# A change to a kernel

A Trainium2 kernel in raw Bass. Each change is traced through the code before it is run; then its result is given, and at the end why.

## The inputs

From the reference program:

~~~python
D_MODEL = 1024
BATCH = 1
SEQ = 512
DEPTH = 1
DEC_BATCH = 8
DEC_SEQ = 1
PAST_LEN = 2048
PAGE_SIZE = 128
HEAD_DIM = 64
N_HEADS = 8
N_KV_HEADS = 2
GROUP = N_HEADS // N_KV_HEADS
ATTN_WIDTH = N_HEADS * HEAD_DIM
KV_WIDTH = N_KV_HEADS * HEAD_DIM
POOL_WIDTH = D_MODEL - ATTN_WIDTH
POOL_WINDOWS = (2, 4, 8, 16)
POOL_GROUP = POOL_WIDTH // len(POOL_WINDOWS)
POOL_BUF = max(POOL_WINDOWS) - 1
IN_WIDTH = ATTN_WIDTH + 2 * KV_WIDTH + POOL_WIDTH
WINDOW = 128
ATTN_BLOCK = 128
N_BUCKETS = 32
MAX_EXACT = 16
REL_MAX_DIST = 128
N_EXPERTS = 32
TOP_K = 4
D_FF = D_MODEL
SWIGLU_LIMIT = 7.0
SWIGLU_ALPHA = 1.702
MOE_BLOCK = 128
EPS = 1e-6
NEG_INF = -1e30
kernel_name = "hybrid_swa_pool_moe_adaln_step"
_drawn_inputs = setup_inputs
def setup_inputs(seed: int = 0) -> dict:
    key = jax.random.key(seed)
    ks = jax.random.split(key, 26)
    def nrm(k, shape, scale):
        return jax.random.normal(k, shape, jnp.float32) * scale
    W_BUF = min(WINDOW, PAST_LEN)
    D = D_MODEL
    return {
        'x_prompt': nrm(ks[0], (BATCH, SEQ, D), 1.0),
        'x_sample': nrm(ks[1], (DEC_BATCH, DEC_SEQ, D), 1.0),
        'cache_k': nrm(ks[2], (DEPTH, DEC_BATCH, W_BUF, N_KV_HEADS, HEAD_DIM), 1.0),
        'cache_v': nrm(ks[3], (DEPTH, DEC_BATCH, W_BUF, N_KV_HEADS, HEAD_DIM), 1.0),
        'state_pool': nrm(ks[4], (DEPTH, DEC_BATCH, POOL_BUF, POOL_WIDTH), 1.0),
        'c_prompt': nrm(ks[5], (BATCH, D), 1.0),
        'c_sample': nrm(ks[6], (DEC_BATCH, D), 1.0),
        'rel_bias': nrm(ks[7], (N_BUCKETS, N_HEADS), 0.5),
        'norm_mix': 1.0 + nrm(ks[8], (DEPTH, D), 0.1),
        'w_ada': nrm(ks[9], (DEPTH, D, 6 * D), D ** -0.5),
        'b_ada': nrm(ks[10], (DEPTH, 6 * D), 0.02),
        'w_in': nrm(ks[11], (DEPTH, D, IN_WIDTH), D ** -0.5),
        'q_norm': 1.0 + nrm(ks[12], (DEPTH, HEAD_DIM), 0.1),
        'k_norm': 1.0 + nrm(ks[13], (DEPTH, HEAD_DIM), 0.1),
        'sinks': nrm(ks[14], (DEPTH, N_HEADS), 1.0),
        'w_pool': nrm(ks[15], (DEPTH, len(POOL_WINDOWS), POOL_GROUP, POOL_GROUP), POOL_GROUP ** -0.5),
        'pool_scale': 0.5 + nrm(ks[16], (DEPTH, POOL_WIDTH), 0.1),
        'w_out': nrm(ks[17], (DEPTH, D, D), D ** -0.5),
        'norm_ffn': 1.0 + nrm(ks[18], (DEPTH, D), 0.1),
        'w_router': nrm(ks[19], (DEPTH, D, N_EXPERTS), D ** -0.5),
        'b_router': nrm(ks[20], (DEPTH, N_EXPERTS), 0.01),
        'w1': nrm(ks[21], (DEPTH, N_EXPERTS, D, 2 * D_FF), D ** -0.5),
        'b1': nrm(ks[22], (DEPTH, N_EXPERTS, 2 * D_FF), 0.01),
        'w2': nrm(ks[23], (DEPTH, N_EXPERTS, D_FF, D), D_FF ** -0.5),
        'b2': nrm(ks[24], (DEPTH, N_EXPERTS, D), 0.01),
    }
def setup_inputs(seed=0):
    import zlib
    import numpy as np
    out = dict(_drawn_inputs(seed))
    spreads = {}
    factors = {'b1': 8.0, 'b2': 8.0}
    for name, (base, spread) in spreads.items():
        noise = np.random.default_rng([zlib.crc32(name.encode()), seed]).standard_normal(out[name].shape)
        drawn = base * np.exp(spread * noise) if base else spread * noise
        out[name] = __import__('jax').numpy.asarray(drawn.astype(out[name].dtype))
    for name, factor in factors.items():
        out[name] = (out[name] * factor).astype(out[name].dtype)
    return out
~~~

## The kernel

This version passes the check below. Parts that the changes do not touch are left out, as marked.

~~~python
from contextlib import ExitStack
import numpy as np
import concourse.bass as bass
from concourse import mybir
from concourse.alu_op_type import AluOpType as ALU
ACT = mybir.ActivationFunctionType
AX_X = mybir.AxisListType.X
F32, F32R, BF16, I32, U32 = (mybir.dt.float32, mybir.dt.float32r, mybir.dt.bfloat16, mybir.dt.int32,
                             mybir.dt.uint32)
P = 128
D = 1024
SEQ, NS = 512, 8
# ... lines 13 to 73 left out
    total, at = [0] * RING, {}
    for unit in LOADS:
        total[SLOT[unit]] += 16 * unit_dmas(*unit)
        at[unit] = total[SLOT[unit]]
# ... lines 78 to 85 left out
def build(nc, i, o):
    m = Record()
    m.i, m.o = i, o
    with ExitStack() as ctx:
# ... lines 90 to 96 left out
        def at(name, shape, dt, offset):
            return nc.alloc_sbuf_tensor_at(name, shape, dt, offset=offset)
# ... lines 99 to 137 left out
        def ot(name, shape, dt=F32):
            t = at(name, shape, dt, over[0])
            over[0] += (int(np.prod(shape[1:])) * size[dt] + 31) // 32 * 32
            assert over[0] <= kept_end
            return t
        raw0 = (kept_end + 63) // 64 * 64
        SLOT_B = 2048 * 4
        m.raw = at("raw", [P, RING, 2048], F32, raw0)
        wproj0 = raw0 + 7 * SLOT_B
        m.w_in = at("w_in_sb", [P, KC, IN_W], F32, wproj0)
        m.w_out = at("w_out_sb", [P, KC, D], F32, wproj0)
        m.Kc = at("Kc", [P, NS, P], F32, raw0 + 6 * SLOT_B)
        m.relrep = at("relrep", [NE + 1, NH, P], F32, raw0 + 6 * SLOT_B)
        m.Vc = at("Vc", [P, NS, P], F32, raw0 + 6 * SLOT_B + 4096)
        H0 = raw0 + UNITS * SLOT_B
        s3 = raw0 + 3 * SLOT_B
        m.w_pool = at("w_pool_sb", [P, 4, P], F32, s3)
        m.sp = at("sp", [NS * BUF, PW], F32, s3 + 2048)
        m.spT = at("spT", [P, 4, NS, BUF], F32, s3 + 4096)
        m.oh_line = at("oh_line_sb", [NE + 1, 3 * P], F32, s3 + 6144)
        m.vrow = at("vrow", [12, P], F32, s3 + 7680)
        m.line = at("line", [P, NH, LINE], F32, raw0 + 4 * SLOT_B)
        m.bada = at("bada", [9, D], F32, raw0 + 4 * SLOT_B + 12288)
        m.crow = at("crow", [9, D], F32, raw0 + 4 * SLOT_B + 12288)
        m.ada_more = [at(f"ada_more{n}", [P, 2048], F32, H0 + place) for n, place in enumerate((81216, 89600, 41216))]
        m.xs = at("xs", [P, TT, D], F32, H0)
        m.hT = at("hT", [P, KC, TOK], F32, H0 + 20480)
        m.mixT = at("mixT", [P, KC, TOK], F32, H0 + 20480)
        m.zero = at("zero", [P, D], F32, H0 + 37120)
        m.qT = at("qT", [P, 4, TOK], F32, H0 + 37120)
        m.kT = at("kT", [P, NKV, TOK], F32, H0 + 45440)
        m.vt = at("vt", [P, TT, KVW], F32, H0 + 49600)
        m.U = at("U", [P, 4, BUF + SEQ], F32, H0 + 52160)
        m.Us = at("Us", [P, 4, NS], F32, H0 + 60608)
        m.xn = at("xn", [P, 2, D], F32, H0 + 60736)
        m.bias = at("bias", [P, NH, 2 * P], F32, H0 + 60736)
        m.gm_s = at("gm_s", [NS, D], F32, H0 + 60736)
        m.g2_s = at("g2_s", [NS, D], F32, H0 + 64832)
        m.bb = at("bb", [NE, 3 * D], F32, H0 + 68928)
        m.bb_lo = at("bb_lo", [NE, 3 * D], F32R, H0 + 68928)
        m.Pb = at("Pb", [P, NH, 2 * P], F32, H0 + 68928)
        m.zs = at("zs", [NS, 768], F32, H0 + 68928)
        m.KcT = at("KcT", [P, NS, P], F32, H0 + 68928)
        m.h2 = at("h2", [P, 2, D], F32, H0 + 68928)
        m.PT = at("PT", [P, 2, 512], F32, H0 + 77120)
        m.sT = at("sT", [P, 64], F32, H0 + 77120)
        m.P64 = at("P64", [64, P], F32, H0 + 77376)
        m.PTs = at("PTs", [P, 64], F32, H0 + 77888)
        m.attn = at("attn", [P, NH * HD], F32, H0 + 81216)
        m.sq = at("sq", [P, 640], F32, H0 + 83264)
        m.qn = at("qn", [P, 512], F32, H0 + 85824)
        m.kd = at("kd", [P, NKV, 2, HD], F32, H0 + 87872)
        m.la = at("la", [P, BUF + SEQ], F32, H0 + 83264)
        m.lb = at("lb", [P, BUF + SEQ], F32, H0 + 85376)
        m.dT = at("dT", [P, SEQ], F32, H0 + 87488)
        m.s2_s = at("s2_s", [NS, D], F32, H0 + 83264)
        m.bb_hi = at("bb_hi", [NE, 3 * D], F32R, H0 + 89600)
        m.gm_bc = at("gm_bc", [P, D], F32, H0 + 89600)
# ... lines 196 to 201 stand in the diff
        m.w_router = at("w_router_sb", [P, KC, NE], F32, H0 + 87488)
        m.oh_s = at("oh_s_sb", [NE + 1, P + 1], F32, H0 + 105984)
        m.relb = at("relb", [NE + 1, NH], F32, H0 + 106528)
        m.rel64 = at("rel64", [NE + 1, NS, NH], F32, H0 + 106560)
        m.kn = at("kn", [P, 2, KVW], F32, H0 + 105984)
        m.h2T = at("h2T", [P, KC, P], F32, H0 + 37120)
        m.junk = at("junk", [P, D], F32, H0 + 41216)
        r0 = H0 + 55936
        r_at = [r0]
        def rt(name, shape, dt=F32):
            t = at(name, shape, dt, r_at[0])
            r_at[0] += (int(np.prod(shape[1:])) * size[dt] + 31) // 32 * 32
            return t
        m.ones_b = rt("ones_b", [P, P], BF16)
        m.tri = rt("tri", [P, P], BF16)
        m.iota_e = rt("iota_e", [P, NE])
        m.tok_no = rt("tok_no", [P, TT])
        m.v8 = rt("v8", [P, TT, 8])
        m.i8 = rt("i8", [P, TT, 8], U32)
        m.idx = rt("idx", [P, TT, TOPK])
        m.ohk = rt("ohk", [P, TT, TOPK, NE])
        m.mask = rt("mask", [P, TT, NE], BF16)
        m.ge = rt("ge", [P, TT, NE])
        m.gmax = rt("gmax", [P, TT])
        m.spare = rt("spare", [P, 1])
        m.gsum = rt("gsum", [P, TT])
        assert r_at[0] <= H0 + 60736, r_at[0] - H0
        e_at = [raw0 + RING * SLOT_B]
        def et(name, shape, dt=F32):
            t = at(name, shape, dt, e_at[0])
            e_at[0] += (int(np.prod(shape[1:])) * size[dt] + 31) // 32 * 32
            return t
        m.rawr = [at(f"rawr{n}", [P, 2048], F32R, raw0 + n * SLOT_B) for n in range(RING)]
        m.hi = et("hi", [P, HI, 1024], F32R)
        m.xg = (et("xg_even", [P, 2, D]), et("xg_odd", [P, 1, D]))
        m.ost = et("ost", [P, D])
        m.bt = et("bt", [12, BIAS_BUFS, 512], F32R)
        e_at[0] = max(e_at[0], H0 + 45696)
        m.sel = et("sel_sb", [12, 9, P], F32R)
        m.sel_row = et("sel_row", [12, 6], F32R)
        m.rows = et("rows_sb", [P, N_ROWS])
        m.offs = et("offs_sb", [P, 3])
        assert e_at[0] <= r0
        x0 = e_at[0]
        m.xTh = (et("xTh_even", [P, 2 * KC, P], F32R), et("xTh_odd", [P, KC, P], F32R))
        m.xTl = (et("xTl_even", [P, 2 * KC, P], F32R), et("xTl_odd", [P, KC, P], F32R))
        m.xT = (at("xT_even", [P, KC, P], F32, x0), at("xT_odd", [P, KC, P], F32, x0 + 2 * KC * P * 4))
        m.gu = et("gu", [P, 4, 512])
        aT0 = e_at[0]
        hi0, xTl0, aTl0 = raw0 + RING * SLOT_B, x0 + 3 * KC * P * 4, aT0 + 2 * KC * P * 4
        m.early = {(1, 1 + n): at(f"early{n}", [P, 2048], F32, place)
                   for n, place in enumerate((aTl0, xTl0, hi0 + SLOT_B, hi0))}
        m.aTh = et("aTh", [P, 2 * KC, P], F32R)
        m.aTl = et("aTl", [P, 2 * KC, P], F32R)
        m.aT = at("aT", [P, KC, P], F32, aT0)
        m.oh = et("oh", [P, TT, 2 * P], BF16)
        assert e_at[0] <= nc.sbuf_usable_end, e_at[0] - nc.sbuf_usable_end
        m.pcol = ot("pcol", [P, 4, TT])
# ... lines 260 to 297 left out
def head(nc, m):
# ... lines 299 to 304 left out
    s.bada_in = signal("bada_in")
    s.nf_in = signal("nf_in")
    s.mt_tr = signal("mt_tr")
# ... lines 308 to 317 left out
    s.bb_in = signal("bb_in")
# ... lines 319 to 346 left out
    s.bb_hi_done = signal("bb_hi_done")
# ... lines 348 to 399 left out
    s.mr_ready = signal("mr_ready")
# ... lines 401 to 405 left out
    s.vector_step = signal("vector_step")
# ... lines 407 to 424 left out
    s.ur_tr = signal("ur_tr")
    s.ur_ready = signal("ur_ready")
    s.ulast_out = signal("ulast_out")
    x_in = [signal(f"x_in{t}") for t in range(TT)]
    ada_in = [signal(f"ada_in{n}") for n in range(ADA_SLOTS + ADA_MORE)]
    h2_free = [signal(f"h2_free{n}") for n in range(2)]
    w1, w2 = i["w1"][0], i["w2"][0]
    out_k, out_v, out_u = o["new_k_prompt"][0, 0], o["new_v_prompt"][0, 0], o["new_pool_prompt"][0, 0]
    sk, sv, su = o["new_k_sample"][0], o["new_v_sample"][0], o["new_pool_sample"][0]
    ck, cv = i["cache_k"][0], i["cache_v"][0]
    ADA = 24
    CHUNKS = ADA // 2
    WHOLE = 8
    def ada_place(n):
        late = ADA_SLOTS + ADA_MORE
        return n if n < late else (n - late) % ADA_SLOTS
    def ada_unit(n):
        a = ada_place(n)
        return m.raw[:, a, :] if a < ADA_SLOTS else m.ada_more[a - ADA_SLOTS][:]
    def ada_landed(n):
        return 16 * (1 + sum(ada_place(k) == ada_place(n) for k in range(n)))
    ada_bank = [bank[2 + c % 2] if c < 4 else bank[2] for c in range(CHUNKS)]
    def tok(t):
        return slice(t * P, t * P + ROWS[t])
    def load_unit(sp, e, p, u):
        if (p, u) in EARLY:
            raw, landed = m.early[p, u][:], m.early_in
        else:
            raw, landed = m.raw[:, SLOT[p, u], :], m.raw_in[SLOT[p, u]]
        if u >= W1_UNITS:
            f = 2 * (u - W1_UNITS)
            src = w2[ds(e), f * P:(f + 2) * P, :].rearrange("e (k p) n -> p (e k) n", k=2)
            sp.dma_start(raw.rearrange("p (k n) -> p k n", k=2), src).then_inc(landed, 16)
        elif ORDER[p] == "A":
            j = u // 4
            for kk in range(2):
                k = 2 * (u % 4) + kk
                src = w1[ds(e), k * P:(k + 1) * P, :].rearrange("e p (h c) -> p (e h) c", h=2)
                sp.dma_start(raw[:, kk * D:(kk + 1) * D].rearrange("p (h c) -> p h c", h=2),
                             src[:, :, j * 512:(j + 1) * 512]).then_inc(landed, 16)
        else:
            src = w1[ds(e), u * P:(u + 1) * P, :].rearrange("e p n -> p (e n)")
            sp.dma_start(raw, src).then_inc(landed, 16)
    m.load_unit = load_unit
    with nc.Block() as block:
        @block.sync
        def _(sp):
            sp.dma_start(m.crow[0:NS, :], i["c_sample"]).then_inc(s.c_in, 16)
            sp.dma_start(m.crow[NS:NS + 1, :], i["c_prompt"]).then_inc(s.c_in, 16)
            def load_x(t):
                src = i["x_prompt"][0, tok(t), :] if t < TP else i["x_sample"].rearrange("b t d -> (b t) d")
                sp.dma_start(m.xs[0:ROWS[t], t, :], src).then_inc(x_in[t], 16)
            def load_ada(n):
                c, half = n // 2, n % 2
                earlier = [k for k in range(n) if ada_place(k) == ada_place(n)]
                if earlier:
                    sp.wait_ge(s.ada_used, earlier[-1] + 1)
                src = i["w_ada"][0, half * 512:(half + 1) * 512, c * 512:(c + 1) * 512]
# ... lines 483 to 489 stand in the diff
                sp.wait_ge(s.mr_ready, c + 1)
                if c > 4:
                    sp.wait_ge(s.mod_out, 16 * (c - 4))
                sp.dma_start(m.modd[k, :, half * 512:half * 512 + 512], m.mrow[:, c % 2, :]).then_inc(s.mod_out, 16)
            for t in range(TT):
                load_ada(t)
                load_x(t)
# ... lines 497 to 510 stand in the diff
                    sp.wait_ge(s.mr_ready, n // 2 - 1)
                    load_bada(n // 4)
                if n in (12, 14, 16, 18):
                    if n == 12:
                        sp.wait_ge(s.z_ready, TT)
                        sp.wait_ge(s.u_ready, 4)
                    k = n - 12
                    sp.dma_start(m.w_out[:, k:k + 2, :],
                                 i["w_out"][0, k * P:(k + 2) * P, :].rearrange("(k p) n -> p k n", p=P)
                                 ).then_inc(s.wout_in, 16)
                if n >= 14 and n % 2 == 0:
                    store_mod(n // 2 - 3)
            sp.wait_ge(s.bb_out, 32)
            sp.wait_ge(s.mod_out, 32)
            def load_bc(k, dst):
                sp.dma_start(dst[:], m.modd[k, NS:NS + 1, :].to_broadcast([P, D])).then_inc(s.bc_in, 16)
            sp.wait_ge(s.ada_used, ADA)
            load_bc(0, m.gm_bc)
            store_mod(9)
            store_mod(10)
            sp.wait_ge(s.mod_out, 16 * 7)
            load_bc(2, m.g2_bc)
            load_bc(1, m.s2_bc)
            store_mod(11)
            for u in range(ADA_SLOTS):
                load_unit(sp, 0, 0, u)
            sp.wait_ge(s.pms_ready, 1)
            sp.wait_ge(s.dTs_ready, 4)
            sp.wait_ge(s.bias64_tr, 1)
            load_unit(sp, 0, 0, 3)
            sp.wait_ge(s.skew_out, 16)
            sp.wait_ge(s.mr_ready, CHUNKS)
            load_unit(sp, 0, 0, 4)
            load_unit(sp, 0, 0, 5)
            sp.wait_ge(s.s_pv, 1)
            load_unit(sp, 0, 0, 6)
            load_unit(sp, 0, 0, UNITS - 1)
            sp.wait_ge(s.ur_ready, 1)
            sp.dma_start(out_u, m.ulast[:]).then_inc(s.ulast_out, 16)
            def store_rows(t):
                n = TURN.index(t)
                sp.wait_ge(s.h2_ready, n + 1)
                sp.dma_start(m.h2d[tok(t), :], m.h2[0:ROWS[t], n % 2, :]).then_inc(h2_free[n % 2], 16)
                sp.dma_start(y_rows(o, t), m.xs[0:ROWS[t], t, :]).then_inc(m.x1_out, 16)
            for t in TURN[:3]:
                store_rows(t)
            sp.wait_ge(s.xo_ready, TT)
            for u in range(7, UNITS - 1):
                load_unit(sp, 0, 0, u)
            sp.wait_ge(m.x1_out, 3 * 16)
            load_unit(sp, 1, 1, 0)
            sp.wait_ge(s.h2_ready, TT)
            load_unit(sp, 1, *EARLY[0])
            sp.wait_ge(s.ulast_out, 16)
            sp.wait_ge(h2_free[0], 3 * 16)
            sp.wait_ge(h2_free[1], 2 * 16)
        @block.gpsimd
        def _(gp):
# ... lines 569 to 574 left out
            for dst, src in ((m.relb[0:NE, :], i["rel_bias"]),
                             (m.rel64[0:NE], i["rel_bias"].unsqueeze(1).to_broadcast([NE, NS, NH])),
                             (m.rel64[NE:NE + 1], i["sinks"].unsqueeze(1).to_broadcast([1, NS, NH])),
                             (m.oh_line[:], i["oh_line"]), (m.oh_s[:], i["oh_s"]),
                             (m.sinks_bc[:], i["sinks"].to_broadcast([P, NH])),
                             (m.qn_bc[:], i["q_norm"].to_broadcast([P, HD])),
                             (m.kn_bc[:], i["k_norm"].to_broadcast([P, HD])),
                             (m.br_bc[:], i["b_router"].to_broadcast([P, NE])),
                             (m.rec[:].rearrange("p g c -> p (g c)"),
                              i["rec"].rearrange("g c -> (g c)").unsqueeze(0).to_broadcast([P, 4 * (BUF + 1)])),
# ... lines 585 to 620 left out
            gp.dma_start(m.nf[:], i["norm_ffn"].to_broadcast([9, D])).then_inc(s.nf_in, 16)
# ... lines 622 to 635 left out
            for g, w in enumerate(WINDOWS):
# ... lines 637 to 639 left out
                while step < w:
# ... lines 641 to 646 left out
                    gp.tensor_tensor(dst[:, lo_:], src[:, lo_:], src[:, lo_ - step:BUF + SEQ - step],
                                     ALU.add).then_inc(s.pool_step, 1)
# ... lines 649 to 682 left out
            gp.tensor_copy(m.found[:, :, :, 0], m.tok_no[:].unsqueeze(1).to_broadcast([P, NE, TT])
# ... lines 684 to 686 left out
            gp.dma_start(m.rows[:], i["rows"].to_broadcast([P, N_ROWS])).then_inc(s.rows_in, 16)
            gp.dma_start(m.offs[:], i["offs"]).then_inc(s.rows_in, 16)
            gp.wait_ge(s.mod_out, 8 * 16)
            gp.wait_ge(s.sc_used, 4 * TP)
            gp.wait_ge(s.pm_ready, 4)
            for v, dst in ((0, m.gm_s), (2, m.g2_s), (1, m.s2_s)):
                gp.dma_start(dst[:], m.modd[v, 0:NS, :]).then_inc(s.bcs_in, 16)
            gp.dma_start(m.w_router[:], i["w_router"][0].rearrange("(k p) n -> p k n", p=P)).then_inc(s.wr_in, 16)
            gates = [n]
            def gate_step(ins):
                ins.then_inc(s.pool_step, 1)
                gates[0] += 1
                gp.wait_ge(s.pool_step, gates[0])
            for n, t in enumerate(TURN[:3]):
                R = ROWS[t]
                gp.wait_ge(s.mask_ready, n + 1)
                gp.wait_ge(s.recip_ready, n + 1)
                ge = m.ge[0:R, t, :]
                g1, g2, g3 = (m.found[0:R, :, t, 2 + a] for a in range(3))
                gate_step(gp.tensor_tensor(ge, ge, m.mask[0:R, t, :], ALU.mult))
                gate_step(gp.tensor_tensor(ge, ge, m.gsum[0:R, t:t + 1].to_broadcast([R, NE]), ALU.mult))
                gate_step(gp.tensor_copy(g1, ge))
                gate_step(gp.tensor_tensor(ge, ge, g1, ALU.subtract))
                gate_step(gp.tensor_copy(g2, ge))
                gate_step(gp.tensor_tensor(ge, ge, g2, ALU.subtract))
                gate_step(gp.tensor_copy(g3, ge))
            gp.wait_ge(s.rows_in, 64)
            gp.wait_ge(s.zero_out, TT * 16)
            gp.wait_ge(s.bb_out, 32)
        @block.scalar
        def _(act):
            for r, name, n in ((0, "norm_mix", 8), (8, "pool_scale", 4)):
                act.dma_start(m.vrow[r:r + n, :], i[name][0].rearrange("(a b) -> a b", b=P)).then_inc(s.vecs_in, 16)
            act.wait_ge(s.c_in, 32)
            nc.scalar.activation(m.crow[:], m.crow[:], ACT.Silu).then_inc(s.c_act, 1)
            def norm_x(t):
                R = ROWS[t]
                act.wait_ge(x_in[t], 16)
                if t >= 2:
                    act.wait_ge(s.x_tr, 2 * t - 2)
                if t:
                    act.wait_ge(s.xn_ready, t)
                nc.scalar.activation(m.xn[0:R, t % 2, :], m.xs[0:R, t, :], ACT.Square,
                                     accum_out=m.ssq[0:R, t:t + 1]).then_inc(s.ssq_ready, 1)
                act.wait_ge(s.ssq_ready, t + 1)
                act.wait_ge(s.eps_ready, 1)
                nc.scalar.activation(m.rstd[0:R, t:t + 1], m.ssq[0:R, t:t + 1], ACT.Sqrt, scale=1.0 / D,
                                     bias=m.eps[0:R, :]).then_inc(s.rms_ready, 1)
                act.wait_ge(s.rstd_ready, t + 1)
                nc.scalar.activation(m.xn[0:R, t % 2, :], m.xs[0:R, t, :], ACT.Copy,
                                     scale=m.rstd[0:R, t:t + 1]).then_inc(s.xn_ready, 1)
            def take_x(t):
                act.wait_ge(s.x_tr, 2 * t + 1)
                R = ROWS[t]
                nc.scalar.copy(m.hT[:, 0:4, tok(t)],
                               bank[0][:].rearrange("p (k n) -> p k n", k=4)[:, :, 0:R]).then_inc(s.xT_act, 1)
            for t in range(TT):
                norm_x(t)
                if t:
# ... lines 746 to 751 stand in the diff
                act.wait_ge(s.qk_tr, t + 1)
                if not t:
                    act.wait_ge(s.zero_out, TT * 16)
                nc.scalar.copy(m.qT[:, :, tok(t)],
                               bank[0][:].rearrange("p (k n) -> p k n", k=4)[:, :, 0:ROWS[t]]).then_inc(s.qT_ready, 1)
            def take_sample_rows():
                act.wait_ge(s.bb_out, 32)
                for g, c0, c1, dst in ((0, 0, 320, m.zs[:, 0:320]), (1, 0, 320, m.zs[:, 320:640]),
                                       (2, 0, 128, m.zs[:, 640:768])):
                    nc.scalar.copy(dst, bank[3][32 * g:32 * g + NS, c0:c1]).then_inc(s.zs_ready, 1)
                nc.scalar.copy(m.uslast[:, 0:192], bank[3][64:64 + NS, 128:320]).then_inc(s.us_rows, 1)
                nc.scalar.copy(m.uslast[:, 192:512], bank[3][96:96 + NS, 0:320]).then_inc(s.us_rows, 1)
                act.wait_ge(s.zs_ready, 3)
            for t in range(TT):
                R, zq, zk = ROWS[t], bank[4 + 2 * (t % 2)], bank[5 + 2 * (t % 2)]
                act.wait_ge(s.z_ready, t + 1)
                if t == TP:
                    take_sample_rows()
                    zq, zk = m.zs[:, 0:512], m.zs[:, 512:768]
                if t:
                    act.wait_ge(s.hss_ready, t)
                nc.scalar.activation(m.sq[0:R, 0:512], zq[0:R, :], ACT.Square).then_inc(s.sq_ready, 1)
                nc.scalar.activation(m.sq[0:R, 512:640], zk[0:R, 0:KVW], ACT.Square).then_inc(s.sq_ready, 1)
                nc.scalar.copy(m.vt[0:R, t, :], zk[0:R, KVW:2 * KVW]).then_inc(s.vt_ready, 1)
                act.wait_ge(s.hss_ready, t + 1)
                if t:
                    act.wait_ge(s.qk_ready, t)
                nc.scalar.activation(m.hrs[0:R, :], m.hss[0:R, :], ACT.Sqrt, scale=1.0 / HD,
                                     bias=m.eps[0:R, :]).then_inc(s.hrms_ready, 1)
                if t:
                    take_qT(t - 1)
            take_qT(TP)
            for g in range(4):
                act.wait_ge(s.u_ready, g + 1)
                if not g:
                    act.wait_ge(s.pad_ready, 3)
                nc.scalar.copy(m.U[:, g, BUF:], bank[4 + g][:]).then_inc(s.U_ready, 1)
            def exps(t):
                act.wait_ge(s.sm_ready, t + 1)
                if t:
                    act.wait_ge(s.o_ready, t)
                c0 = 0 if t else P
                for h in range(NH):
                    e = nc.scalar.activation(m.Pb[:, h, c0:], m.Pb[:, h, c0:], ACT.Exp, bias=m.negm[:, h:h + 1],
                                             accum_out=m.den[:, h:h + 1])
                    if h % 2:
                        e.then_inc(s.p_ready, 1)
                nc.scalar.activation(m.esink[:], m.esink[:], ACT.Exp).then_inc(s.e_ready, 1)
            def take_PT(t, pairs):
                for j in pairs:
                    act.wait_ge(s.pt_tr, 4 * t + j + 1)
                    if 4 * t + j >= 2:
                        act.wait_ge(s.pv_done, 4 * t + j - 1)
                    if t:
                        nc.scalar.copy(m.PT[:, j % 2, :], bank[j % 2][:]).then_inc(s.pt_ev, 1)
                    else:
                        nc.scalar.copy(m.PT[:, j % 2, :].rearrange("p (a b n) -> p a b n", a=2, b=2)[:, :, 1, :],
# ... lines 809 to 843 left out
                        act.wait_ge(s.rt_ready, n)
                    nc.scalar.copy(m.h2T[:, 4 * half:4 * half + 4, 0:ROWS[t]],
                                   bank[half][:].rearrange("p (k n) -> p k n", k=4)[:, :, 0:ROWS[t]]
                                   ).then_inc(s.h2T_ready, 1)
            def store_rows(t):
                n = TURN.index(t)
                act.wait_ge(s.h2_ready, n + 1)
                act.dma_start(m.h2d[tok(t), :], m.h2[0:ROWS[t], n % 2, :]).then_inc(h2_free[n % 2], 16)
                act.dma_start(y_rows(o, t), m.xs[0:ROWS[t], t, :]).then_inc(m.x1_last, 16)
            def gate_exps(t):
                R = ROWS[t]
                act.wait_ge(s.gate_in, TURN.index(t) + 1)
                nc.scalar.activation(m.ge[0:R, t, :], m.logits[0:R, t, :], ACT.Exp, bias=m.gmax[0:R, t:t + 1])
                nc.scalar.activation(m.v8[0:R, t, 0:TOPK], m.v8[0:R, t, 0:TOPK], ACT.Exp, bias=m.gmax[0:R, t:t + 1],
                                     accum_out=m.gsum[0:R, t:t + 1]).then_inc(s.gate_exp, 1)
            warmed = [0]
            def table(function):
                if warmed[0]:
                    act.wait_ge(s.warm, warmed[0])
                warmed[0] += 1
                nc.scalar.activation(m.spare[:], m.eps[:], function).then_inc(s.warm, 1)
            squares(0)
            act.wait_ge(s.s_step, 2)
            nc.scalar.activation(m.P64[:], m.P64[:], ACT.Exp, bias=m.s64[:, 1:2],
                                 accum_out=m.s64[:, 2:3]).then_inc(s.s_exp, 1)
            act.wait_ge(s.s_step, 3)
            nc.scalar.activation(m.s64[:, 3:4], m.s64[:, 3:4], ACT.Exp).then_inc(s.s_exp, 1)
            table(ACT.Sqrt)
            take_h2T(0)
            squares(1)
            take_h2T(1)
            squares(2)
            squares(TP)
            store_rows(TP)
            take_h2T(2)
            table(ACT.Exp)
            gate_exps(0)
            gate_exps(1)
            gate_exps(2)
            table(ACT.Sqrt)
            take_h2T(TP)
            squares(3)
            store_rows(3)
            take_h2T(3)
            table(ACT.Exp)
            gate_exps(TP)
            gate_exps(3)
        @block.vector
        def _(v):
            steps = [0]
            def step(ins):
                ins.then_inc(s.vector_step, 1)
                steps[0] += 1
                v.wait_ge(s.vector_step, steps[0])
            v.memset(m.eps[:], EPS).then_inc(s.eps_ready, 1)
            v.wait_ge(s.vecs_tr, 1)
            v.tensor_copy(m.vecsT[:], bank[7][:, 0:12]).then_inc(s.vecs_ready, 1)
            v.wait_ge(s.c_tr, 1)
# ... lines 902 to 915 stand in the diff
                                            ALU.add)
                if c in (8, 9):
                    step(added)
                    v.wait_ge(s.nf_in, 16)
                    added = v.scalar_tensor_tensor(m.mrow[:, c % 2, :], m.mrow[:, c % 2, :], 1.0,
                                                   m.nf[:, c % 2 * 512:c % 2 * 512 + 512], ALU.add, ALU.mult)
                added.then_inc(s.mr_ready, 1)
            for t in range(TT):
                R = ROWS[t]
                v.wait_ge(s.rms_ready, t + 1)
                v.reciprocal(m.rstd[0:R, t:t + 1], m.rstd[0:R, t:t + 1]).then_inc(s.rstd_ready, 1)
                if t:
                    v.wait_ge(s.x_tr, 2 * t)
                    v.tensor_copy(m.hT[:, 4:8, tok(t - 1)],
                                  bank[1][:].rearrange("p (k n) -> p k n", k=4)).then_inc(s.xT_dve, 1)
                if t in (2, TP):
                    mod_row(t // 2 - 1)
            v.wait_ge(s.x_tr, 2 * TT)
            v.tensor_copy(m.hT[:, 4:8, tok(TP)],
                          bank[1][:].rearrange("p (k n) -> p k n", k=4)[:, :, 0:NS]).then_inc(s.xT_dve, 1)
            v.wait_ge(s.small_in, 12 * 16)
            v.wait_ge(s.pad_ready, 2)
            v.tensor_copy(m.relrep[:], m.relb[:].unsqueeze(2).to_broadcast([NE + 1, NH, P])).then_inc(s.rel_ready, 1)
            mod_row(2)
            mod_row(3)
            v.wait_ge(s.mt_tr, 4)
            v.tensor_copy(m.modT[:].rearrange("p c n -> p (c n)"), bank[7][:, 0:144]).then_inc(s.modT_ready, 1)
            v.wait_ge(s.modT_ready, 1)
            v.wait_ge(s.vecs_ready, 1)
            step(v.scalar_tensor_tensor(m.g1T[:], m.modT[:, 8:16, :], 1.0,
                                        m.vecsT[:, 0:8].unsqueeze(2).to_broadcast([P, 8, 9]), ALU.add, ALU.mult))
            v.wait_ge(s.xT_act, TT)
            v.wait_ge(s.xT_dve, TT)
            for k in range(KC):
                v.tensor_scalar(m.hT[:, k, 0:SEQ], m.hT[:, k, 0:SEQ], m.g1T[:, k, 8:9], m.modT[:, k, 8:9],
                                ALU.mult, ALU.add).then_inc(s.h_ready, 1)
                if k % 2:
                    for h in (k - 1, k):
                        v.wait_ge(s.line_tr, h + 1)
                        v.tensor_copy(m.line[:, h, :], bank[6 + h % 2][:, 0:LINE]).then_inc(s.line_ready, 1)
            step(v.tensor_tensor(m.hT[:, :, SEQ:TOK], m.hT[:, :, SEQ:TOK], m.g1T[:, :, 0:NS], ALU.mult))
            v.tensor_tensor(m.hT[:, :, SEQ:TOK], m.hT[:, :, SEQ:TOK], m.modT[:, 0:8, 0:NS],
                            ALU.add).then_inc(s.h_ready, 1)
            v.wait_ge(s.bias64_tr, 1)
            v.tensor_copy(m.bias64[:], bank[6][0:64, 0:P + 1]).then_inc(s.bias64_ready, 1)
            v.wait_ge(s.bb_hi_done, 1)
            v.tensor_tensor(m.bb_lo[:], m.bb[:], m.bb_hi[:].bitcast(F32), ALU.subtract).then_inc(s.bb_lo_done, 1)
            def take_kT(t):
                v.wait_ge(s.qk_tr, t + 1)
                v.tensor_copy(m.kT[:, :, tok(t)], bank[1][:, 0:2 * P].rearrange("p (k n) -> p k n", k=2)
                              [:, :, 0:ROWS[t]]).then_inc(s.kT_ready, 1)
            for t in range(TT):
                R, zq, zk = ROWS[t], bank[4 + 2 * (t % 2)], bank[5 + 2 * (t % 2)]
                if t == TP:
                    zq, zk = m.zs[:, 0:512], m.zs[:, 512:768]
                v.wait_ge(s.sq_ready, 2 * t + 2)
                if t:
                    v.wait_ge(s.hrs_ready, t)
                v.tensor_reduce(m.hss[0:R, :], m.sq[0:R, :].rearrange("p (h d) -> p h d", d=HD), AX_X,
                                ALU.add).then_inc(s.hss_ready, 1)
# ... lines 976 to 980 left out
                v.tensor_tensor(m.qn[0:R, :].rearrange("p (h d) -> p h d", d=HD),
                                zq[0:R, :].rearrange("p (h d) -> p h d", d=HD),
                                m.hrs[0:R, 0:NH].unsqueeze(2).to_broadcast([R, NH, HD]), ALU.mult)
                keys = m.kn[0:R, t // TP, :].rearrange("p (g d) -> p g d", d=HD)
                v.tensor_tensor(keys, zk[0:R, 0:KVW].rearrange("p (g d) -> p g d", d=HD),
                                m.hrs[0:R, NH:].unsqueeze(2).to_broadcast([R, NKV, HD]), ALU.mult).then_inc(s.kn_raw, 1)
                v.wait_ge(s.kn_raw, 2 * t + 1)
                v.tensor_tensor(m.qn[0:R, :].rearrange("p (h d) -> p h d", d=HD),
                                m.qn[0:R, :].rearrange("p (h d) -> p h d", d=HD),
                                m.qn_bc[0:R, :].unsqueeze(1).to_broadcast([R, NH, HD]), ALU.mult)
                v.tensor_tensor(keys, keys, m.kn_bc[0:R, :].unsqueeze(1).to_broadcast([R, NKV, HD]),
# ... lines 992 to 1004 left out
            for g, w in enumerate(WINDOWS):
                step(v.tensor_reduce(m.dTs[:, g, :], m.spT[:, g, :, BUF + 1 - w:], AX_X, ALU.add))
            v.wait_ge(s.Us_ready, 1)
            step(v.tensor_tensor(m.dTs[:], m.dTs[:], m.Us[:], ALU.add))
# ... lines 1009 to 1011 left out
            def scores(t, banks):
# ... lines 1013 to 1015 left out
                for j in banks:
# ... lines 1017 to 1021 left out
                    v.scalar_tensor_tensor(m.Pb[:, heads, c0:],
                                           bank[4 + j][:].rearrange("p (a n) -> p a n", a=2)[:, :, c0:],
                                           HD ** -0.5, m.bias[:, heads, c0:], ALU.mult,
                                           ALU.add).then_inc(s.sc_used, 1)
# ... lines 1026 to 1032 left out
            def sums(t):
                v.wait_ge(s.e_ready, t + 1)
                step(v.tensor_tensor(m.den[:], m.den[:], m.esink[:], ALU.add))
# ... lines 1036 to 1038 left out
            def normed(t):
# ... lines 1040 to 1046 left out
                v.tensor_tensor(m.attn[:].rearrange("p (h d) -> p h d", d=HD),
                                bank[3][:].rearrange("p (h d) -> p h d", d=HD),
                                m.rden[:].unsqueeze(2).to_broadcast([P, NH, HD]), ALU.mult).then_inc(s.attn_ready, 1)
# ... lines 1050 to 1081 left out
            def sample_softmax():
                v.wait_ge(s.s_tr, 1)
                v.wait_ge(s.bias64_ready, 1)
                step(v.scalar_tensor_tensor(m.P64[:], bank[3][0:64, 0:P], HD ** -0.5, m.bias64[:, 0:P], ALU.mult,
                                            ALU.add))
# ... lines 1087 to 1092 left out
                step(v.tensor_tensor(m.s64[:, 2:3], m.s64[:, 2:3], m.s64[:, 3:4], ALU.add))
# ... lines 1094 to 1104 left out
            def route(t):
                R, n = ROWS[t], TURN.index(t)
                v.wait_ge(s.rt_ready, n + 1)
                v.tensor_tensor(m.logits[0:R, t, :], bank[2][0:R, 0:NE], m.br_bc[0:R, :],
                                ALU.add).then_inc(s.logit_ready, 1)
# ... lines 1110 to 1114 left out
                step(v.tensor_tensor(m.ohk[0:R, t], m.iota_e[0:R, :].unsqueeze(1).to_broadcast([R, TOPK, NE]),
                                     m.idx[0:R, t, :].unsqueeze(2).to_broadcast([R, TOPK, NE]), ALU.is_equal))
                with nc.allow_low_precision("counts up to 1"):
                    v.tensor_reduce(m.mask[0:R, t, :], m.ohk[0:R, t].rearrange("p k e -> p e k"), AX_X,
                                    ALU.add).then_inc(s.mask_ready, 1)
# ... lines 1120 to 1128 left out
            def mixed(t):
# ... lines 1130 to 1143 left out
                v.tensor_tensor(m.xs[0:R, t, :], m.xs[0:R, t, :], m.h2[0:R, n % 2, :], ALU.add).then_inc(s.x1_ready, 1)
# ... lines 1145 to 1149 left out
                v.tensor_tensor(m.h2[0:R, n % 2, :], m.h2[0:R, n % 2, :], s2[0:R, :], ALU.add).then_inc(s.h2_ready, 1)
# ... lines 1151 to 1173 left out
        def _(pe):
# ... lines 1175 to 1183 left out
            def ada(n):
                c, half = n // 2, n % 2
                pe.wait_ge(ada_in[ada_place(n)], ada_landed(n))
                if n >= WHOLE and half == 0 and c % 2:
                    pe.wait_ge(s.pm_done, (c - WHOLE // 2) // 2 + 1)
                if not half and c >= 2:
                    pe.wait_ge(s.mr_ready, c - 1 if c < 4 else c)
                for k in range(4):
                    last = mm(ada_bank[c][32 * k:32 * k + 9, :], m.cT[:, 4 * half + k, :],
# ... lines 1193 to 1205 left out
            def turn_mod(c):
                pe.wait_ge(s.mr_ready, c + 1)
                for b in range(4):
                    last = tr(bank[7][:, (4 * c + b) * 9:(4 * c + b + 1) * 9], m.mrow[:, c % 2, b * P:(b + 1) * P],
# ... lines 1210 to 1245 left out
            for t in range(TT):
# ... lines 1247 to 1254 left out
                if t == TP:
                    pe.wait_ge(s.mr_ready, 4)
# ... lines 1257 to 1344 left out
            for t in range(TP):
# ... lines 1346 to 1358 left out
                pe.wait_ge(s.mr_ready, 2 * t + 5)
# ... lines 1360 to 1376 left out
            pe.wait_ge(s.mr_ready, CHUNKS)
# ... lines 1378 to 1482 left out
def experts(nc, m):
# ... lines 1484 to 1547 left out
    with nc.Block() as block:
        @block.sync
        def _(sp):
# ... lines 1551 to 1570 left out
            sp.dma_start(m.gf[:], m.modd[3, NS:NS + 1, :].to_broadcast([P, D])).then_inc(gf_in, 16)
# ... lines 1572 to 1595 left out
        def _(gp):
# ... lines 1597 to 1627 left out
            def scatter(p):
                n = ROWS_PER[ORDER[p]]
                for b in range(blocks(ORDER[p])):
# ... lines 1631 to 1634 left out
                    gp.indirect_dma_start(yd_of[n],
                                          bass.IndirectOffsetOnAxis(ap=m.slot_tok[:, p % 6, b:b + 1], axis=0),
                                          out_rows(p, b), None, bounds_check=limit[n], oob_is_err=False,
                                          compute_op=ALU.add).then_inc(scat_done, 16)
# ... lines 1639 to 1656 left out
            def one(x):
# ... lines 1658 to 1672 left out
                gp.indirect_dma_start(m.yd, bass.IndirectOffsetOnAxis(ap=m.slot_tok[:, 0, 0:1], axis=0),
                                      m.ost[:], None, bounds_check=limit[1], oob_is_err=False,
                                      compute_op=ALU.add).then_inc(scat_done, 16)
# ... lines 1676 to 1681 left out
            gp.tensor_tensor(m.yf[:, 1, :], m.yf[:, 1, :], m.xf[:, 1, :], ALU.add).then_inc(f_added, 1)
# ... lines 1683 to 1802 left out
        def _(v):
# ... lines 1804 to 1810 left out
            def one_hot(p):
# ... lines 1812 to 1820 left out
                if parts == 1:
                    v.tensor_tensor(m.oh[:, :, 0:n], at.unsqueeze(2).to_broadcast([P, TT, n]),
                                    slot.unsqueeze(1).to_broadcast([P, TT, n]), ALU.is_equal).then_inc(oh_ready, 1)
                else:
                    shape = [P, TT, parts, n]
                    v.tensor_tensor(m.oh[:, :, 0:P].rearrange("p t (q n) -> p t q n", q=parts),
                                    at.unsqueeze(2).unsqueeze(3).to_broadcast(shape),
                                    slot.unsqueeze(1).unsqueeze(2).to_broadcast(shape),
# ... lines 1829 to 1838 left out
            def slots(n, b, buf, count):
                found = bank[6][:, 0:5 * b].rearrange("p (b w) -> p b w", w=5)
                v.tensor_reduce(m.slot_raw[:, 0:b], found[:, :, 0:2], AX_X, ALU.add).then_inc(idx_step, 1)
                if count > 1:
                    v.tensor_reduce(m.slot_gate[:, buf, 0:b], found[:, :, 2:5], AX_X, ALU.add)
                v.wait_ge(idx_step, count)
                v.tensor_scalar(m.slot_tok[:, buf, 0:b], m.slot_raw[:, 0:b], float(n),
                                m.offs[:, n // 2:n // 2 + 1], ALU.mult, ALU.add).then_inc(idx_ready, 1)
# ... lines 1847 to 1852 left out
            def glu(c, h, before):
# ... lines 1854 to 1856 left out
                v.scalar_tensor_tensor(up, up, 1.0, gate, ALU.add, ALU.mult).then_inc(act_ready, 1)
# ... lines 1858 to 1899 left out
            def ranks():
                both = [P, NE, NE]
                step(v.scalar_tensor_tensor(m.key[:], m.cnt[:], float(NE), row(C_KEY, NE), ALU.mult, ALU.add))
                step(v.tensor_tensor(m.cmp[:], m.key[:].unsqueeze(1).to_broadcast(both),
                                     m.key[:].unsqueeze(2).to_broadcast(both), ALU.is_gt))
                step(v.tensor_reduce(m.rank[:], m.cmp[:], AX_X, ALU.add))
                step(v.tensor_tensor(m.cmp[:], m.rank[:].unsqueeze(1).to_broadcast(both),
                                     row(C_RANK, NE).unsqueeze(2).to_broadcast(both), ALU.is_equal))
                step(v.tensor_tensor(m.cmp[:], m.cmp[:], row(C_NO, NE).unsqueeze(1).to_broadcast(both), ALU.mult))
                step(v.tensor_reduce(m.ex[:], m.cmp[:], AX_X, ALU.add))
                v.tensor_copy(m.eid[:, 0:NE], m.ex[:]).then_inc(eid_ready, 1)
            def extra_passes():
                step(v.memset(m.zero_e[:], 0.0))
                step(v.tensor_scalar(m.over[:], m.cnt[:], -float(RANK_CAP[-1]), None, ALU.add))
# ... lines 1914 to 1919 left out
                for j in range(1, 4):
                    step(v.scalar_tensor_tensor(m.nov[:], m.over[:], float(j * P), m.nov[:], ALU.is_gt, ALU.add))
                step(v.tensor_tensor_scan(m.ends[:], m.nov[:], m.zero_e[:], 0.0, ALU.add, ALU.add))
                step(v.tensor_tensor(m.starts[:], m.ends[:], m.nov[:], ALU.subtract))
                both = [P, EXTRAS, NE]
                over = row(C_NO, EXTRAS).unsqueeze(2).to_broadcast(both)
                step(v.tensor_tensor(m.behind[:], over, m.ends[:].unsqueeze(1).to_broadcast(both), ALU.is_ge))
                step(v.tensor_tensor(m.begun[:], over, m.starts[:].unsqueeze(1).to_broadcast(both), ALU.is_ge))
                step(v.tensor_tensor(m.begun[:], m.begun[:], m.behind[:], ALU.subtract))
                step(v.tensor_reduce(m.base[:], m.behind[:], AX_X, ALU.add))
                step(v.tensor_scalar(m.eid[:, NE:NE + EXTRAS], m.base[:], float(NE - 1), None, ALU.min))
                step(v.tensor_tensor(m.over[:], m.cnt[:], m.over[:], ALU.subtract))
                step(v.scalar_tensor_tensor(m.over[:], m.starts[:], -float(P), m.over[:], ALU.mult, ALU.add))
                step(v.tensor_tensor(m.begun[:], m.begun[:], m.over[:].unsqueeze(1).to_broadcast(both), ALU.mult))
                step(v.tensor_reduce(m.base[:], m.begun[:], AX_X, ALU.add))
                step(v.scalar_tensor_tensor(m.base[:], row(C_NO, EXTRAS), float(P), m.base[:], ALU.mult, ALU.add))
                v.tensor_copy(m.eid[:, NE + EXTRAS:NE + EXTRAS + 1], m.ends[:, NE - 1:NE]).then_inc(extra_ready, 1)
            def gates():
# ... lines 1938 to 1940 left out
                step(v.tensor_tensor(ge, ge, m.gsum[:, 3:5].unsqueeze(2).to_broadcast(both), ALU.mult))
# ... lines 1942 to 1951 left out
            v.tensor_reduce(m.slot_gate[:, 0, 0:1], bank[6][:, 8:11].unsqueeze(1), AX_X, ALU.add).then_inc(gates_ready, 1)
# ... lines 1953 to 2004 left out
            def one(x):
                v.wait_ge(pc_ready, x * 3 + (2 * NE + 1))
                v.scalar_tensor_tensor(m.oh[:, :, 0:P], m.pcol[:, 0, :].unsqueeze(2).to_broadcast([P, TT, P]), m.bcol[:, 0:1],
                                       row(C_SLOT, P).unsqueeze(1).to_broadcast([P, TT, P]), ALU.subtract,
# ... lines 2009 to 2020 left out
            for t in range(TT):
# ... lines 2022 to 2024 left out
                if t != 1:
                    v.wait_ge(f_scaled, t + 1)
                    v.tensor_tensor(y, y, x, ALU.add).then_inc(f_ready, 1)
        @block.tensor
        def _(pe):
# ... lines 2030 to 2072 left out
            def row_of(n):
                return m.sel_row[:, n:n + 1].to_broadcast([12, P])
# ... lines 2075 to 2338 left out
~~~

## The check

Each version is built for the chip and then run in the instruction-level simulator with its race detector on. The run must end, and the outputs must be finite and agree with the reference within bounds. A version can fail by a data race, a semaphore race, a deadlock, NaN or inf, wrong values, a read of memory that it has not written, or a refusal by the build. The simulator fills memory that was never written with NaN and refuses most reads of bytes that still belong to an earlier tile.

## Change 1, to the kernel above

~~~diff
--- before.py
+++ after.py
@@ -196,6 +196,7 @@
         m.g2_bc = at("g2_bc", [P, D], F32, H0 + 93696)
         m.s2_bc = at("s2_bc", [P, D], F32, H0 + 97792)
         m.nf = at("nf", [9, D], F32, H0 + 97792)
+        m.bada_1 = at("bada_1", [9, D], F32, H0 + 97792)
         m.mrow = at("mrow", [9, 2, 512], F32, H0 + 101888)
         m.ulast = at("ulast", [BUF, PW], F32, H0 + 101888)
         m.uslast = at("uslast", [NS, PW], F32, H0 + 81216)
@@ -483,7 +484,7 @@
                 sp.dma_start(ada_unit(n).rearrange("p (k n) -> p k n", k=4),
                              src.rearrange("(k p) n -> p k n", p=P)).then_inc(ada_in[ada_place(n)], 16)
             def load_bada(q):
-                sp.dma_start(m.bada[:], i["b_ada"][0:1, q * D:(q + 1) * D].to_broadcast([9, D])
+                sp.dma_start((m.bada_1 if q == 1 else m.bada)[:], i["b_ada"][0:1, q * D:(q + 1) * D].to_broadcast([9, D])
                              ).then_inc(s.bada_in, 16)
             def store_mod(c):
                 k, half = (c - 4) // 2, c % 2
@@ -497,14 +498,13 @@
             load_ada(TT)
             sp.wait_ge(s.c_tr, 1)
             load_bada(0)
+            load_bada(1)
             for n in range(TT + 1, WHOLE):
                 load_ada(n)
             for n in range(4):
                 sp.dma_start(m.w_in[:, 2 * n:2 * n + 2, :],
                              i["w_in"][0, 2 * n * P:(2 * n + 2) * P, :].rearrange("(k p) n -> p k n", p=P)
                              ).then_inc(win_in[n], 16)
-            sp.wait_ge(s.mr_ready, 2)
-            load_bada(1)
             for n in range(WHOLE, ADA):
                 load_ada(n)
                 if n % 4 == 2:
@@ -746,6 +746,7 @@
                     take_x(t - 1)
             take_x(TP)
             act.wait_ge(s.ada_used, WHOLE)
+            act.wait_ge(s.mr_ready, WHOLE // 2)
             act.wait_ge(s.bb_in, 32)
             nc.scalar.copy(m.bb_hi[:], m.bb[:]).then_inc(s.bb_hi_done, 1)
             def take_qT(t):
@@ -902,14 +903,14 @@
             v.tensor_copy(m.cT[:].rearrange("p k n -> p (k n)"), bank[6][:, 0:72]).then_inc(s.cT_ready, 1)
             def mod_row(c):
                 v.wait_ge(s.ada_used, 2 * c + 2)
-                v.wait_ge(s.bada_in, 16 * (c // 2 + 1))
+                v.wait_ge(s.bada_in, 16 * max(c // 2 + 1, 2))
+                shift = (m.bada_1 if c // 2 == 1 else m.bada)[:, c % 2 * 512:c % 2 * 512 + 512]
                 if c >= 2:
                     if c < 6:
                         v.wait_ge(s.mt_tr, c - 1)
                     else:
                         v.wait_ge(s.mod_out, 16 * (c - 5))
-                added = v.tensor_tensor(m.mrow[:, c % 2, :], ada_bank[c][0:9, :], m.bada[:, c % 2 * 512:c % 2 * 512 + 512],
-                                        ALU.add)
+                added = v.tensor_tensor(m.mrow[:, c % 2, :], ada_bank[c][0:9, :], shift, ALU.add)
                 for q in range(1, 4):
                     step(added)
                     added = v.tensor_tensor(m.mrow[:, c % 2, :], m.mrow[:, c % 2, :], ada_bank[c][32 * q:32 * q + 9, :],
~~~

### Trace

1. The diff, hunk by hunk.
 - Allocation: `bada_1`, [9, 1024] F32, at H0+97792.
 - `load_bada(q)`: q = 1 now targets `bada_1`.
 - SP order: `load_bada(1)` follows `load_bada(0)`, and `wait_ge(s.mr_ready, 2)` is gone.
 - ACT: a wait `mr_ready >= 4` before the `bb_hi` copy.
 - `mod_row`: the `bada_in` threshold becomes 16 * max(c // 2 + 1, 2), and `shift` picks the buffer.

2. Bytes of `bada_1`: H0+97792 to H0+101888. `mrow` starts at 101888, so it only touches. `ada_more[1]` covers 89600 to 97792 and also only touches; `ada_more[0]` ends at 89408. `g2_bc` ends at 97792. The real overlaps are `s2_bc`, `nf` and `bb_hi` (89600 + 12288 = 101888). The expert tensors that cross this range belong to the later phase, except `m.early[(1, 1)]`, which SP loads at the end of the head, after `h2_ready >= TT`.

3. Which write of `bb_hi` could land on a live `bada_1`? ACT runs `nc.scalar.copy(m.bb_hi[:], m.bb[:])`. The readers of `bada_1` are c = 2 and c = 3, at the first addition of each `mod_row`. That addition is followed by `step(added)`, and the last addition increments `mr_ready`. After c = 3 the value is 4. ACT now waits for WHOLE // 2 = 4, so both reads have ended. The old wait, `ada_used >= 8`, would not have covered the vector read; the new line does.

4. Could `nf` or `s2_bc` arrive early? The waits before the `nf` DMA are left out. Its bytes also lie inside `bb_hi`, so the passing code must order it after the reads of `bb_hi`, which come after the ACT write and hence after `mr_ready` 4. `load_bc(1, m.s2_bc)` follows `ada_used >= 24` and `mod_out >= 112`, where `mod_out` depends on later rows. Both are transitively behind.

5. Semaphore `bada_in`. Can the two loads in flight be confused? The Trainium skill's DMA page warns that two DMAs sharing a semaphore can fill an intermediate count. For c = 0, 1, 2, 3 the threshold is 32, and only the full 16 of both loads reach it. The third load is issued at n = 10, after `mr_ready >= 10 // 2 - 1 = 4`, so no third increment can meet a wait for 32. For c = 4 and 5 the wait is 48. At n = 14 the wait is `mr_ready >= 6`, then 64; n = 18 gives 8 and 80; n = 22 gives 10 and 96. Each threshold is complete.

6. Overwrite of `bada`. Load 0 is read by c = 0 and 1; load 2 replaces it after `mr_ready` 4. Load 3 waits for 6, after c = 4 and 5. `crow` shares these bytes, and load 0 still follows `c_tr >= 1`. Load 1 no longer touches them at all.

7. What else did the removed `mr_ready >= 2` guard? The following loads are `load_ada(8)` and later. The slots named by the code are the three raw ones (`range(ADA_SLOTS)` is followed by unit 3) and three `ada_more`, so late = 6. n = 8 goes to place 2, whose earlier user is k = 2, giving `ada_used >= 3`. n = 9 goes to place 0 after k = 6, giving `ada_used >= 7`. n = 23 goes to place 2 after k = 20, giving 21. Each load has its own guard. The `w_in` loads came before the removed wait already. `w_out` and `store_mod` keep their waits.

8. Does the new ACT wait close a cycle? `mod_row(0)` and `(1)` run in the vector loop at t = 2 and 4, and need `bada_in` 32, issued by SP before `load_ada(6)`. `mod_row(2)` and `(3)` need `ada_used` 6 and 8, plus `mt_tr` 1 and 2. They stand before the vector's `wait_ge(s.bb_hi_done, 1)`, and after only `x_tr`, `small_in`, `pad_ready` and its copies. ACT has finished all `take_x` calls by then. On PE, `ada(6)` asks for `mr_ready` 2 and `turn_mod(1)` asks for 2. The vector makes `bb_lo` only after `mt_tr >= 4`, so PE matmuls needing `bb_lo` cannot precede the first turns. The exact PE order is partly left out; nothing printed makes it wait for `bb_hi` earlier.

9. Operands: `shift` is a [9, 512] slice at partition 0 in F32, the other input being PSUM, so there is one PSUM tensor input. Columns 0:512 and 512:1024 match c % 2. Biases 1024 to 2047 serve c = 2 and 3, as q = 1 states.

10. Weighing: the riskiest new access is the early DMA into bytes of `bb_hi`, closed by `act.wait_ge(s.mr_ready, WHOLE // 2)`. The shared count is closed by the threshold of 32. What remains is the hidden PE order and the hidden wait for `nf`. A pass is the forecast.

Verdict before the run: it passes the check (chance of passing: 89 in 100).

### Result

The version passed the check. It also gave the right result on a Trainium2 chip.

## Why change 1 passed

A near version failed with a data race:

~~~text
RaceCondition: Single-core race (core 0)
WRITE(bb_hi_127) without proper synchronization with prior op READ(bada_1_132) which is DVE instruction #27, but this WRITE is only synchronized with DVE instructions through #26.
Prior Instruction I-957 : DVE TensorTensor wait:S[mt_tr]>=2 out=[dt.float32@mrow_133_set+512:[[1024, 9], [1, 512]]] in=[dt.float32@bank3_set:[[512, 9], [1, 512]], dt.float32@bada_1_132_set+512:[[1024, 9], [1, 512]]] op=AluOpType.add  update:S[vector_step]++1
Current Instruction I-640 : ACT TensorCopy wait:S[bb_in]>=32 out=[dt.float32r@bb_hi_127_set:[[3072, 32], [1, 3072]]] in=[dt.float32@bb_109_set:[[3072, 32], [1, 3072]]]  update:S[bb_hi_done]++1
~~~

From that version to this one:

~~~diff
--- before.py
+++ after.py
@@ -747,4 +747,5 @@
             take_x(TP)
             act.wait_ge(s.ada_used, WHOLE)
+            act.wait_ge(s.mr_ready, WHOLE // 2)
             act.wait_ge(s.bb_in, 32)
             nc.scalar.copy(m.bb_hi[:], m.bb[:]).then_inc(s.bb_hi_done, 1)
~~~

`bada_1` and `bb_hi` share bytes: `bb_hi` starts at H0+89600 and holds 3072 × 4 = 12288 bytes, to H0+101888, while `bada_1` fills H0+97792 to H0+101888. The vector engine reads `bada_1` in `mod_row(2)` and `mod_row(3)`; ACT later writes `bb_hi` with `nc.scalar.copy(m.bb_hi[:], m.bb[:])`.

`act.wait_ge(s.mr_ready, WHOLE // 2)` keeps this right. `mod_row(3)` reads `bada_1` in its first addition, steps through the rest, and only its last addition raises `mr_ready` to 4. `ada_used >= 8` says that the PE has finished its first eight `ada` units, and nothing about the vector read.

The near version lacks just that line. Its message names I-957, the vector read of `bada_1` at offset 512 with bank3 and `mt_tr` >= 2, which is c = 3, against I-640, the ACT write of `bb_hi`. The write was ordered only through DVE #26, and the read is #27.

The rule comes from the message and the code: a write by one engine into bytes that another engine reads needs a wait or a barrier that implies the last read. Before the change no `bada_1` existed; `bada` lay elsewhere, so these bytes had no such reader.

The early second load is safe because the first four rows wait for `bada_in` 32, the full count of both loads.

The trace in hindsight. The forecast was right, by the right cause. Step 3 decided it: the `bada_1` reads end before `mr_ready` 4. Step 5 settled the shared count, which recounts to 32, 48, 64, 80 and 96.

Step 8 is false in "after only `x_tr`, `small_in`, `pad_ready` and its copies": the vector loop ahead of `mod_row(2)` also waits for `rms_ready`, up to 5. ACT raises it in `norm_x`, before the new wait, so no cycle follows.

Step 4 rested on left-out lines for the `nf` DMA, and step 8 on left-out PE lines. The simulator pass shows no race and no deadlock in either there; the chip run gave the right result.

To carry over. When a DMA target moves into bytes that another engine's later write covers, check that this writer waits on a semaphore raised after the last read of the new buffer, and not on one that only the other input's producer raises.
